# A change to a kernel

A Trainium2 kernel in raw Bass. Each change is traced through the code before it is run; then its result is given, and at the end why.

## The inputs

From the reference program:

~~~python
D_MODEL = 1024
BATCH = 1
SEQ = 512
DEPTH = 1
EPS = 1e-6
A_GROUPS = 8
A_GROUP_DIM = D_MODEL // A_GROUPS
A_WIDTH = A_GROUPS * A_GROUP_DIM
CHUNK = 128
B_HEADS = 8
B_HEAD_DIM = D_MODEL // 16
B_V_DIM = 2 * B_HEAD_DIM
QK_WIDTH = B_HEADS * 2 * B_HEAD_DIM
B_WIDTH = B_HEADS * B_V_DIM
Q_BLOCK = 128
IN_COLS = 2 * A_WIDTH + 2 * QK_WIDTH + B_WIDTH
N_GROUPS = 4
EXPERTS_PER_GROUP = 8
N_EXPERTS = N_GROUPS * EXPERTS_PER_GROUP
TOP_K = 2
D_EXPERT = D_MODEL // 4
MOE_BLOCK = 128
CHUNK_2 = 64
SB_BLOCK = 128
DN_HEADS = 4
DN_DK = 128
DN_DV = 128
DN_CONV = 4
SB_HEADS = 8
SB_DH = 64
DN_WIDTH = DN_HEADS * DN_DV
SB_WIDTH = SB_HEADS * SB_DH
N_BRANCH = 2
A_QKV1 = 2 * DN_HEADS * DN_DK + DN_WIDTH
A_Z1 = A_QKV1 + DN_WIDTH
A_B1 = A_Z1 + DN_HEADS
A_A1 = A_B1 + DN_HEADS
B_QKV1 = A_A1 + 3 * SB_WIDTH
B_Z1 = B_QKV1 + SB_WIDTH
G1 = B_Z1 + N_BRANCH * D_MODEL
PROJ_WIDTH = G1
_drawn_inputs = setup_inputs
def setup_inputs(seed=0):
    out = dict(first_inputs(seed))
    for name, value in second_inputs(seed + 1).items():
        if name != "x":
            out[name + "_2"] = value
    return out
def setup_inputs(seed=0):
    import zlib
    import numpy as np
    out = dict(_drawn_inputs(seed))
    spreads = {}
    factors = {'v_norm_g': 3.841,
     'b_s': 3.051,
     'q_norm_g': 4.395,
     'k_norm_g': 2.943,
     'lambda_k1': 5.281,
     'lambda_q2': 5.657,
     'sub_norm_g': 4.047,
     'b_gate': 3.865,
     'b_rg': 6.009,
     'b_re': 4.889,
     'norm_gain_2': 5.877,
     'b_gate_2': 8.0,
     'dn_out_gain_2': 8.0,
     'sb_q_gain_2': 8.0,
     'sb_k_gain_2': 8.0}
    for name, (base, spread) in spreads.items():
        noise = np.random.default_rng([zlib.crc32(name.encode()), seed]).standard_normal(out[name].shape)
        drawn = base * np.exp(spread * noise) if base else spread * noise
        out[name] = __import__('jax').numpy.asarray(drawn.astype(out[name].dtype))
    for name, factor in factors.items():
        out[name] = (out[name] * factor).astype(out[name].dtype)
    return out
~~~

## The kernel

This version passes the check below. Parts that the changes do not touch are left out, as marked.

~~~python
import collections
from contextlib import ExitStack
import concourse.bass as bass
import concourse.mybir as mybir
F32 = mybir.dt.float32
F32R = mybir.dt.float32r
I32 = mybir.dt.int32
U32 = mybir.dt.uint32
ALU = mybir.AluOpType
ACT = mybir.ActivationFunctionType
AX_X = mybir.AxisListType.X
MUL, ADD, SUB, MAX, MIN = ALU.mult, ALU.add, ALU.subtract, ALU.max, ALU.min
P = 128
BANKS = 8
BANK = 512
EPS = 1e-6
NEG = -1.0e30
class Signal:
    def __init__(self, sem, step=1):
        self.sem, self.step, self.count, self.at, self.counting = sem, step, 0, {}, True
    def mark(self, *event):
        self.count += self.step
        if event:
            assert self.counting or self.at[event] >= self.count, event
            if self.counting:
                self.at[event] = self.count
        return self.sem, self.step
    def also(self, *event):
        if self.counting:
            self.at[event] = self.count
# ... lines 31 to 38 left out
    def wait_ge(self, sem, value):
        if value > self.past.get(sem.name, 0):
            self.past[sem.name] = value
            self.e.wait_ge(sem, value)
# ... lines 43 to 54 left out
class Banks:
    def __init__(self):
        self.of = {}
        self.begin()
    def begin(self):
        self.full, self.inside, self.before = collections.deque(range(BANKS)), [None] * BANKS, {}
    def take(self, key):
        b = self.full.popleft()
        self.before[key], self.inside[b], self.of[key] = self.inside[b], key, b
    def filled(self, key):
        self.full.append(self.of[key])
def build(nc, x, norm1_g, w_in, v_norm_g, w_s, b_s, q_norm_g, k_norm_g, lambda_q1, lambda_k1,
          lambda_q2, lambda_k2, sub_norm_g, w_up_a, w_up_b, w_gate, b_gate, w_out, norm2_g, w_rg,
          b_rg, w_re, b_re, w1, w3, w2, norm_gain_2, w_in_2, b_gate_2, conv_w_2, a_log_2,
# ... lines 69 to 74 left out
    KD = D // P
    HB = 4
# ... lines 77 to 81 left out
    NG, NE = w_rg.shape[2], w_re.shape[2]
    EPG = NE // NG
    DE = w1.shape[3]
    TOPK = 2
    CAP = 64
    DEPTH = 4
    EXTRA = (SEQ * TOPK) // (CAP + 1)
    NTILE = NE + EXTRA
# ... lines 90 to 113 left out
    W = sb("work", [P, 4, UNIT])
# ... lines 115 to 121 left out
    PS = ctx.enter_context(nc.psum_tensor("PS", [P, BANKS, BANK], F32))
# ... lines 123 to 158 left out
    for name, ap, n in (
# ... lines 160 to 167 left out
        column_loads.append((vrows[at:at + n, :], ap))
    for name, g in (("q1", q_norm_g), ("k1", k_norm_g), ("q2", sb_q_gain_2), ("k2", sb_k_gain_2)):
        at = column(name, g, 1)
        for half in range(2):
            column_loads.append((vrows[at:at + 1, 64 * half:64 * half + 64], g))
# ... lines 173 to 179 left out
    for name, v in (("lq1", lambda_q1), ("lk1", lambda_k1), ("lq2", lambda_q2), ("lk2", lambda_k2)):
        rows[name] = small(HD)[0:1, :]
        row_loads.append((rows[name], v))
    router_bias = small(NG + NE)[0:1, :]
    row_loads += [(router_bias[:, 0:NG], b_rg), (router_bias[:, NG:], b_re)]
    for name, v in (("alog", a_log_2), ("dtb", dt_bias_2)):
        rows[name] = small(DH)[0:1, :]
        row_loads.append((rows[name], v))
# ... lines 188 to 198 left out
    info = small(2, NTILE)[0:CAP]
# ... lines 200 to 209 left out
    xs = W[:, 0:2, :].rearrange("p a n -> p (a n)").rearrange("p (i d) -> p i d", i=NT)
    xw = W[:, 2:4, :].rearrange("p a n -> p (a n)").rearrange("p (i d) -> p i d", i=NT)
    x1 = m_all[:, :].rearrange("p (i d) -> p i d", i=NT)
    mg = m_all[:, :].rearrange("p (k n) -> p k n", k=KD)
    gate = W[:, 0:2, :].rearrange("p a n -> p (a n)").rearrange("p (k n) -> p k n", k=KD)
    gate_a = [y_plain[:, k // HB, HB + k % HB, :] for k in range(KD)]
    gate_b = W[:, 1:3, :].rearrange("p a n -> p (a n)").rearrange("p (k n) -> p k n", k=KD)
    h2t = W[:, 2:4, :].rearrange("p a n -> p (a n)").rearrange("p (k n) -> p k n", k=KD)
    merge_tmp = T[:, 4608:4608 + 2 * BANK].rearrange("p (a n) -> p a n", a=2)
    units, unit = [], {}
    def matrix(name, src, rows_, c0):
        unit[name] = len(units), rows_ // BANK
        for r in range(rows_ // BANK):
            units.append([(lambda a: a.rearrange("p (k n) -> p k n", k=HB),
# ... lines 224 to 234 stand in the diff
                       w2[0, n].rearrange("(p k) n -> p k n", k=2))])
    W_IN, W_G, W_IN2 = w_in[0], w_gate[0], w_in_2[0]
    B_A = 4 * NH
    QKV_B = B_A + NB
    Z_B = QKV_B + 3 * SBH * SBD
    G_2 = Z_B + SBH * SBD
    for b in range(2):
        matrix(("va", b), W_IN, D, D + BANK * b)
        matrix(("u", b), W_IN, D, BANK * b)
    for half in range(2):
        matrix(("q", half), W_IN, D, 2 * D + BANK * half)
        if half == 0:
            for b in range(2):
# ... lines 248 to 256 left out
    MOE = len(units)
# ... lines 258 to 262 left out
    TWO = len(units)
# ... lines 264 to 267 left out
    LATE = len(units)
    for b, name in enumerate(("qb", "kb", "vb")):
# ... lines 270 to 280 left out
    UNITS = len(units)
    raw_slot, split_slot, raw_prior, split_prior = {}, {}, {}, {}
    raw_in, split_in = {}, {}
    for j in range(UNITS):
        raw_slot[j] = j % NR if j < MOE + 2 else (j - MOE - 2) % (NR + LENT_RAW) if j < TWO else \
            (j - TWO) % NR if j < LATE else 0 if j < unit["g2a", 0][0] else (j - unit["g2a", 0][0]) % NR
# ... lines 287 to 292 left out
    def split_place(j):
        s = split_slot[j]
        if s < NS:
            return whi[:, s, :], wlo[:, s, :]
        if s == NS + 2:
            return tuple(a[:, HB:2 * HB, :].rearrange("p k n -> p (k n)") for a in (yhi, ylo))
        at = slice(HB * (s - NS), HB * (s - NS) + HB)
        return tuple(a[:, at, :].rearrange("p k n -> p (k n)") for a in (hthi, htlo))
    pe, ve, ac, po = (Signal(sem(f"{n}_done")) for n in ("tensor", "vector", "scalar", "pool"))
# ... lines 302 to 308 left out
    xg_got = [landing(f"tokens{i}") for i in range(DEPTH)]
# ... lines 310 to 312 left out
    ov_xg, ov_w, ov_y = (landing(f"over_{n}") for n in ("tokens", "weights", "rows"))
    signals = [pe, ve, ac, po, *x_got, vec_got, row_got, ba_got, ws_got, wr_got, xw_got, xn_put, x1_put, x2_got,
               out_put, *raw_got, *gate_put, *gate_got, *xg_got, yo_put, *x2_tile, ov_pe, ov_ve, ov_ac, ov_xg, ov_w, ov_y]
    bank = Banks()
    def inside(*key):
        return PS[:, bank.of[key] if not pe.counting else 0, :]
    def emptied(key):
        done = ("out", *(key or ()))
        return ve[done] if done in ve.at else ac[done] if done in ac.at else (pe.sem, 0)
# ... lines 322 to 349 left out
    both, is_place, val = tmp_(NT, NE), tmp_(2 * NT, CAP), tmp_(2 * NT, 2 * NTILE)
# ... lines 351 to 353 left out
    SG = W[0:CAP, 3, 512:512 + 2 * DE].rearrange("p (u n) -> p u n", u=2)
    HID = W[0:CAP, 3, 1024:1024 + 2 * DE].rearrange("p (u n) -> p u n", u=2)
    GHI = yhi[:, 0:2, :].rearrange("p u (k n) -> p u k n", k=KD)
    GLO = ylo[:, 0:2, :].rearrange("p u (k n) -> p u k n", k=KD)
# ... lines 358 to 363 left out
    osg = W[0:CAP, 3, D + BANK:D + BANK + DE]
    oht = W[:, 3, D + BANK + DE:D + BANK + DE + 2 * CAP].rearrange("p (k n) -> p k n", k=2)
    OVB = [PS[:, n, :] for n in range(4)]
# ... lines 367 to 377 left out
    S, vn = places.pop(0), places.pop(0)
# ... lines 379 to 401 left out
    def tensor(e):
        on = Waits(e)
        def fresh(*key):
            bank.take(key)
            on.wait_ge(*emptied(bank.before[key]))
            return PS[:, bank.of[key], :]
# ... lines 408 to 410 left out
        def passes(o, lh, ll, rh, rl, start, stop):
            e.matmul(o, lh, rh, start=start, stop=False)
            e.matmul(o, lh, rl, start=False, stop=False)
            return e.matmul(o, ll, rh, start=False, stop=stop)
        def normalise(tag):
            on.wait_ge(*po["ident"])
            on.wait_ge(*ve[tag, "xs"])
            for k in range(KD):
                ps = fresh(tag, k)
# ... lines 420 to 422 left out
                bank.filled((tag, k))
                if tag == "n2" and k:
                    router(k - 1)
        def normalise_by_tile(tag):
# ... lines 427 to 429 left out
            for i in range(NT):
                on.wait_ge(*(ve[tag, "xs", i] if i < NT - 1 else ac[tag, "xs", i]))
                for k in range(KD):
                    if i == 0:
                        on.wait_ge(*emptied(bank.before[tag, k]))
                    m = turn(PS[:, bank.of[tag, k], i * P:i * P + P], xs[:, i, k * P:k * P + P])
                    if i == NT - 1:
                        m.then_inc(*pe.mark(tag, k))
                        bank.filled((tag, k))
        def router(k):
            on.wait_ge(*wr_got["all"])
            on.wait_ge(*ve["out", "n2", k])
            e.matmul(PS[0:NG + NE, bank.of["logits",], :], wr[:, k, :], h2t[:, k, :], start=k == 0, stop=False)
        def halves(j):
            return (a.rearrange("p (k n) -> p k n", k=HB) for a in split_place(j))
        def part(name, b, kh, turned, hi, lo, ready=None, by_k=None):
            j0, n = unit[name, b]
            j, last = j0 + kh, kh == n - 1
            wh, wl = halves(j)
            for c in range(HB):
                cols, key = slice(c * P, c * P + P), (name, b, c)
                if kh == 0:
                    bank.take(key)
                ps = PS[:, bank.of[key], :]
                for k in range(HB):
                    kk = kh * HB + k
                    on.wait_ge(*ve["lo", j])
                    if ready:
                        on.wait_ge(*ready)
                    if kh == 0 and k == 0:
                        on.wait_ge(*emptied(bank.before[key]))
                    if by_k:
                        on.wait_ge(*by_k(kk))
                    if turned:
                        m = passes(ps, wh[:, k, cols], wl[:, k, cols], hi[:, kk, :], lo[:, kk, :],
                                   kk == 0, kk == n * HB - 1)
                    else:
                        m = passes(ps, hi[:, kk, cols], lo[:, kk, cols], wh[:, k, :], wl[:, k, :],
                                   kk == 0, kk == n * HB - 1)
                    if k == HB - 1 and last:
                        m.then_inc(*pe.mark(*key))
                        bank.filled(key)
                        if c == HB - 1:
                            pe.also("unit", j)
                    elif k == HB - 1 and c == HB - 1:
                        m.then_inc(*pe.mark("unit", j))
                    yield
        def product(name, b, turned, hi, lo, ready=None, by_k=None, first=0):
            for kh in range(first, unit[name, b][1]):
                for _ in part(name, b, kh, turned, hi, lo, ready, by_k):
                    pass
        def natural_in_steps(name, b, ready):
            j0, n = unit[name, b]
            parts = [tuple(halves(j0 + kh)) for kh in range(n)]
            kt = n * HB
            for c in range(HB):
                cols = slice(c * P, c * P + P)
                ps = fresh(name, b, c)
                for kk in range(kt):
                    wh, wl = parts[kk // HB]
                    on.wait_ge(*ve["lo", j0 + kk // HB])
                    on.wait_ge(*ready)
                    m = passes(ps, hthi[:, kk, cols], htlo[:, kk, cols], wh[:, kk % HB, :], wl[:, kk % HB, :],
                               kk == 0, kk == kt - 1)
                    if kk < kt - 1:
                        yield
                m.then_inc(*pe.mark(name, b, c))
                bank.filled((name, b, c))
                if c == HB - 1:
                    for kh in range(n):
                        pe.also("unit", j0 + kh)
# ... lines 501 to 503 left out
        ps = fresh("vectors")
        e.transpose(ps[:, 0:P], vrows[:, :], ident).then_inc(*pe.mark("vectors"))
        bank.filled(("vectors",))
        normalise_by_tile("n1")
        h_ready = ve["out", "n1", KD - 1]
        for b in range(2):
            product("va", b, False, hthi, htlo, by_k=lambda k: ve["out", "n1", k])
            if b == 0:
                on.wait_ge(*po["spatial"])
                for half in range(2):
                    ps = fresh("wst", half)
# ... lines 515 to 517 left out
                    bank.filled(("wst", half))
                    ps = fresh("bsb", half)
# ... lines 520 to 522 left out
                    bank.filled(("bsb", half))
            product("u", b, True, hthi, htlo, h_ready)
            vn_a = tiles(W[:, 0, :])
            for g in range(4):
                gg = b * 4 + g
                ps = fresh("z", gg)
# ... lines 529 to 534 left out
                bank.filled(("z", gg))
        def turn_block(tag, b, src, ready):
            on.wait_ge(*ready)
            s = tiles(src)
            for c in range(HB):
                ps = fresh("turned", tag, b, c)
# ... lines 541 to 543 left out
                bank.filled(("turned", tag, b, c))
        def scores(b, n):
            h, i = steps[n]
            w = P * (i + 1)
            for c in range(2):
                ps = fresh("scores", b, n, c)
# ... lines 550 to 553 left out
                bank.filled(("scores", b, n, c))
        def turn_weights(b, n):
            h, i = steps[n]
            ps = fresh("weights", b, n)
# ... lines 558 to 561 left out
            bank.filled(("weights", b, n))
        def times_v(b, n):
            h, i = steps[n]
            if i == 0:
                fresh("o", b, h)
            ps = PS[:, bank.of["o", b, h], :]
# ... lines 568 to 573 left out
            if i == NT - 1:
                bank.filled(("o", b, h))
        def finish(b, n):
# ... lines 577 to 579 left out
            ps = fresh("yb", b * 4 + h)
# ... lines 581 to 584 left out
            bank.filled(("yb", b * 4 + h))
        yb_ready = lambda k: ve["out", "yb", k]
        def beside_attention(half):
            for b in range(2):
                for kh in range(2):
                    yield from part(("ga", "gb")[half], b, kh, True, hthi, htlo, h_ready)
# ... lines 591 to 594 left out
        for half in range(2):
            product("q", half, False, hthi, htlo, h_ready, first=half)
            if half == 0:
                product("ua", 0, True, yhi, ylo, by_k=lambda k: ve["ya", k])
                ps = fresh("nlam")
                on.wait_ge(*ve["lam"])
                e.matmul(ps[:, 0:1], ones[0:1, :], lam3[0:1, :], start=True, stop=True).then_inc(*pe.mark("nlam"))
                bank.filled(("nlam",))
# ... lines 603 to 630 left out
        fresh("logits")
# ... lines 632 to 634 left out
        for i in range(NT):
            m = e.matmul(PS[0:NG + NE, bank.of["logits",], i * P:i * P + P], router_bias, ones[0:1, :], start=False,
                         stop=i == NT - 1)
        m.then_inc(*pe.mark("logits"))
        bank.filled(("logits",))
        ps = fresh("lg")
# ... lines 641 to 645 left out
        bank.filled(("lg",))
        ps = fresh("rank")
# ... lines 648 to 655 left out
        bank.filled(("rank",))
        ps = fresh("info")
        on.wait_ge(*ve["val"])
        for n in range(2 * NT):
            m = e.matmul(ps[0:CAP, 0:2 * NTILE], is_place[:, n, :], val[:, n, :], start=n == 0, stop=n == 2 * NT - 1)
        m.then_inc(*pe.mark("info"))
        bank.filled(("info",))
        def bring(n):
            ps = fresh("bring", n)
            pv = ps.rearrange("p (k n) -> p k n", k=KD)
            on.wait_ge(*xg_got[n % DEPTH][n])
            for k in range(KD):
                m = turn(pv[:, k, :], XG[:, n % DEPTH, k::KD])
            m.then_inc(*pe.mark("bring", n))
            bank.filled(("bring", n))
        def hand_over(n):
            ps = fresh("hidden", n)
            pv = ps[:, 0:2 * CAP].rearrange("p (k n) -> p k n", k=2)
            on.wait_ge(*ve["out", "up", n])
            for k in range(2):
# ... lines 676 to 696 stand in the diff
            for half in range(2):
                bank.take(("down", n, half))
            for half in range(2):
                cols, key = slice(half * BANK, half * BANK + BANK), ("down", n, half)
                on.wait_ge(*emptied(bank.before[key]))
                on.wait_ge(*ve["lo", j])
                on.wait_ge(*ve["out", "hidden", n])
                for k in range(2):
                    m = passes(PS[0:CAP, bank.of[key], :], HHI[:, u, k, :], HLO[:, u, k, :], wh[:, k, cols],
                               wl[:, k, cols], k == 0, k == 1)
                m.then_inc(*pe.mark(*key))
                bank.filled(key)
            pe.also("unit", j)
        bring(0)
# ... lines 711 to 720 stand in the diff
        v = e.value_load(ov_ids[0:1, EXTRA:EXTRA + 1], min_val=0, max_val=EXTRA)
        with e.If(v):
            more = Waits(e)
            more.wait_ge(*ve["experts"])
            more.wait_ge(*ac["experts"])
            more.wait_ge(*yo_put[NE - 1])
            for j in range(EXTRA):
                more.wait_ge(*ov_xg[j])
                pv = OVB[0].rearrange("p (k n) -> p k n", k=KD)
                for k in range(KD):
                    m = e.transpose(pv[:, k, :], oxg[:, k::KD], ident[0:CAP, 0:CAP])
                m.then_inc(*ov_pe.mark("bring", j))
                more.wait_ge(*ov_ve["tokens", j])
                more.wait_ge(*ov_w[j])
                for k in range(KD):
                    m = e.matmul(OVB[1][0:CAP, :], ogt[:, k, :], w13[:, :, k, :], start=k == 0, stop=k == KD - 1)
                m.then_inc(*ov_pe.mark("up", j))
                pv2 = OVB[0][:, 0:2 * CAP].rearrange("p (k n) -> p k n", k=2)
                more.wait_ge(*ov_ve["gated", j])
# ... lines 740 to 751 left out
        def to_natural(blk):
            for c in range(HB):
                ch = blk * HB + c
                ps = fresh("natural", ch)
# ... lines 756 to 759 left out
                bank.filled(("natural", ch))
# ... lines 761 to 764 left out
        ps = fresh("ba")
        on.wait_ge(*ve["ba split"])
        for k in range(KD):
            m = passes(ps[0:NB, :], wbah[:, k, :], wbal[:, k, :], hthi[:, k, :], htlo[:, k, :], k == 0, k == KD - 1)
        m.then_inc(*pe.mark("ba"))
        bank.filled(("ba",))
        ps = fresh("dta")
        e.matmul(ps[:, 0:DH], ones[0:1, :], rows["dtb"], start=True, stop=True)
        e.matmul(ps[:, DH:2 * DH], ones[0:1, :], rows["alog"], start=True, stop=True).then_inc(*pe.mark("dta"))
        bank.filled(("dta",))
        product("za", 0, True, hthi, htlo, h_ready)
        ps = fresh("bat")
# ... lines 777 to 780 left out
        bank.filled(("bat",))
        to_natural(2)
        product("zb", 0, True, hthi, htlo, h_ready)
        ps = fresh("sums")
# ... lines 785 to 795 left out
        bank.filled(("sums",))
        def turn4(i, name, src):
            ps = heads(fresh(name, i))
# ... lines 799 to 801 left out
            bank.filled((name, i))
        def mm4(i, name, l, r):
            ps = heads(fresh(name, i))
# ... lines 805 to 807 left out
            bank.filled((name, i))
        def delta_tile(i):
# ... lines 810 to 819 left out
            ps = fresh("decay", i)
            e.matmul(ps, ones, GR.rearrange("p h n -> p (h n)"), start=True, stop=True).then_inc(*pe.mark("decay", i))
            bank.filled(("decay", i))
# ... lines 823 to 825 left out
            mm4(i, "kk", kT_, kbT)
# ... lines 827 to 850 left out
            for c in range(2):
# ... lines 852 to 856 left out
                ps = heads(fresh(("kv", c), i))
# ... lines 858 to 862 left out
                bank.filled((("kv", c), i))
                ps = heads(fresh(("qS", c), i))
# ... lines 865 to 870 left out
                bank.filled((("qS", c), i))
# ... lines 872 to 893 left out
        def delta_output():
            on.wait_ge(*ve["O"])
            for h in range(DH):
                ps = fresh("ya2", h)
# ... lines 898 to 900 left out
                bank.filled(("ya2", h))
        def product_around(name, b, hi, lo, ready, early):
            j0, n = unit[name, b]
            for c in range(HB):
                bank.take((name, b, c))
            for kh in range(2):
                j = j0 + kh
                wh, wl = halves(j)
                for c in range(HB):
                    key = name, b, c
                    on.wait_ge(*ve["lo", j])
                    on.wait_ge(*ready)
                    if kh == 0:
                        on.wait_ge(*emptied(bank.before[key]))
                    for k in range(HB):
                        kk, cols = kh * HB + k, slice(c * P, c * P + P)
                        m = passes(PS[:, bank.of[key], :], hi[:, kk, cols], lo[:, kk, cols], wh[:, k, :],
                                   wl[:, k, :], kk == 0, kk == KD - 1)
                    if kh:
                        m.then_inc(*pe.mark(*key))
                        bank.filled(key)
                    elif c == HB - 1:
                        m.then_inc(*pe.mark("unit", j))
                if kh == 0:
                    early()
            pe.also("unit", j)
# ... lines 927 to 929 left out
        def stick_scores(h, j):
            R = slice(64 * (h % 2), 64 * (h % 2) + 64)
            ps = fresh("stick", h, j)
# ... lines 933 to 936 left out
        def stick_weights(h, j):
            u, ps = h % 2, PS[:, bank.of["stick", h, j], :]
# ... lines 939 to 946 left out
            bank.filled(("stick", h, j))
        def stick_values(h):
            u, pair = h % 2, h // 2
            if u == 0:
                fresh("stick out", pair)
            o3 = tiles(PS[:, bank.of["stick out", pair], :])
# ... lines 953 to 960 left out
            if u:
                bank.filled(("stick out", pair))
        def stick_out(pair):
            ps = fresh("yb2", pair)
# ... lines 965 to 968 left out
            bank.filled(("yb2", pair))
# ... lines 970 to 991 left out
    def vector(e):
        on = Waits(e)
        tt, ts, stt = e.tensor_tensor, e.tensor_scalar, e.scalar_tensor_tensor
        t_at[0] = TEMPORARIES
        next_unit = [0]
        def settle():
            on.wait_ge(*ve.now())
        def red(o, a, op, neg=False):
            return e.tensor_reduce(o, a, AX_X, op, negate=neg)
        def split():
            j = next_unit[0]
            next_unit[0] += 1
            hi, lo = split_place(j)
            on.wait_ge(*ac["hi", j])
            tt(lo, raw_place(j), as_f32(hi), SUB).then_inc(*ve.mark("lo", j))
# ... lines 1007 to 1011 left out
        def inverse_root(tag, n):
# ... lines 1013 to 1015 left out
            stt(h, y, -0.5, y, MUL, MUL).then_inc(*ve.mark())
# ... lines 1017 to 1019 left out
            stt(r, h, 1.5, y, ADD, MUL).then_inc(*ve.mark())
            return r
        def normalise(tag, gains, before=()):
# ... lines 1023 to 1025 left out
            ve.also("inverse", tag)
# ... lines 1027 to 1029 left out
            ve.also(tag, "xs")
            for b in before:
                b()
            for k in range(KD):
# ... lines 1034 to 1036 left out
                else:
                    on.wait_ge(*ac["hi", tag, k])
                    stt(htlo[:, k, :], inside(tag, k), gains[:, k:k + 1], as_f32(hthi[:, k, :]), MUL,
# ... lines 1040 to 1058 left out
        for b in range(2):
# ... lines 1060 to 1072 left out
            for g in range(4):
# ... lines 1074 to 1079 left out
                stt(tiles(tmp), tiles(inside("z", gg)), gv[:, gg:gg + 1],
# ... lines 1081 to 1084 left out
                tt(tmp, tmp, ut[:, g, :], MUL).then_inc(*ve.mark("gated", gg))
# ... lines 1086 to 1088 left out
        for n, (a, c) in enumerate((("lq1", "lk1"), ("lq2", "lk2"))):
# ... lines 1090 to 1093 left out
        ve.also("lam sums")
# ... lines 1095 to 1124 left out
        def combine(b, n):
# ... lines 1126 to 1135 left out
            stt(S_[:, u, 0, 0:w], S_[:, u, 0, 0:w], sm[:, 4:5], S_[:, u, 1, 0:w], MUL, ADD).then_inc(
# ... lines 1137 to 1149 left out
        def finish(b, n):
# ... lines 1151 to 1155 left out
            stt(ylo[:, hh, :], inside("yb", hh), sg8, as_f32(yhi[:, hh, :]), MUL, SUB).then_inc(
# ... lines 1157 to 1162 left out
        for half in range(2):
# ... lines 1164 to 1166 left out
            if half:
# ... lines 1168 to 1170 left out
                ve.also("first merged 1")
# ... lines 1172 to 1201 left out
        ve.also("attention")
# ... lines 1203 to 1223 left out
        ve.also("merge end")
# ... lines 1225 to 1272 left out
        stt(el2, oh1, NEG, el, MUL, ADD).then_inc(*ve.mark())
# ... lines 1274 to 1287 left out
        for n, oh in enumerate((oh1, oh2)):
# ... lines 1289 to 1300 left out
        for m in range(2, SEQ // CAP):
            settle()
            stt(xtra, cnt, float(CAP * m), xtra, ALU.is_gt, ADD).then_inc(*ve.mark())
# ... lines 1304 to 1346 left out
        on.wait_ge(*po["tokens"])
# ... lines 1348 to 1355 left out
        for n in range(2):
            of = slice(n * NT, (n + 1) * NT)
            tt(val[:, of, 0:NTILE], is_tile[:, of], bc(tok_f, [P, NT, NTILE]), MUL).then_inc(*ve.mark())
        tt(val[:, :, NTILE:], is_tile, bc(wt.rearrange("p a b -> p (a b)"), [P, 2 * NT, NTILE]), MUL).then_inc(
            *ve.mark("val"))
        on.wait_ge(*pe["info"])
        e.tensor_copy(info.rearrange("p c n -> p (c n)"), inside("info")[0:CAP, 0:2 * NTILE]).then_inc(
            *ve.mark("out", "info"))
        beyond = tmp_(NTILE)[0:CAP, :]
        settle()
        ts(beyond, info[:, 0, :], 0.0, float(2 * SEQ), ALU.is_equal, MUL).then_inc(*ve.mark())
        settle()
        stt(idx[:, :], info[:, 0, :], -1.0, beyond, ADD, ADD).then_inc(*ve.mark("idx"))
        ovf, ovn = tmp_(EXTRA, NE), tmp_(EXTRA)
        tt(ovf, incl.unsqueeze(1).broadcast_to([P, EXTRA, NE]), bc(count_up[:, 0:EXTRA], [P, EXTRA, NE]),
           ALU.is_le).then_inc(*ve.mark())
        settle()
        red(ovn, ovf, ADD).then_inc(*ve.mark())
        settle()
        ts(ovn, ovn, float(NE - 1), None, MIN).then_inc(*ve.mark())
        settle()
# ... lines 1377 to 1388 stand in the diff
            u = n % 2
# ... lines 1390 to 1412 stand in the diff
                hidden(n)
                if next_unit[0] < TWO:
                    split()
        ve.also("experts")
        settle()
        v = e.value_load(ov_ids[0:1, EXTRA:EXTRA + 1], min_val=0, max_val=EXTRA)
        with e.If(v):
            more = Waits(e)
            more.wait_ge(*ac["experts"])
            more.wait_ge(*yo_put[NE - 1])
            for j in range(EXTRA):
                more.wait_ge(*ov_pe["bring", j])
                tt(ogt, OVB[0].rearrange("p (k n) -> p k n", k=KD), bc(g2p, [P, KD, CAP]), MUL).then_inc(
                    *ov_ve.mark("tokens", j))
                more.wait_ge(*ov_ac["sigmoid", j])
                tt(osg, osg, OVB[1][0:CAP, 0:DE], MUL).then_inc(*ov_ve.mark())
                more.wait_ge(*ov_ve.now())
                stt(osg, osg, info[:, 1, NE + j:NE + j + 1], OVB[1][0:CAP, DE:2 * DE], MUL, MUL).then_inc(
                    *ov_ve.mark("gated", j))
# ... lines 1432 to 1463 left out
        def silu(ch):
            on.wait_ge(*ac["conv sigmoid", ch])
            a = CV[:, ch % HB, :]
            tt(a, a, SGB[:, ch % 2, :], MUL).then_inc(*ve.mark("silu", ch))
        for blk in range(3):
# ... lines 1469 to 1471 left out
            for c in range(HB):
# ... lines 1473 to 1478 left out
                for k in range(LEAD):
                    settle()
                    stt(a, UB[:, u, k:k + SEQ], cw[:, ch, k:k + 1], a, MUL, ADD).then_inc(*ve.mark())
                ve.also("conv", ch)
                left.append(ch)
                while len(left) > (c < HB - 1):
                    silu(left.pop(0))
        def silu_gate(name, dst):
            for c in range(HB):
                on.wait_ge(*ac[name, "sigmoid", c])
# ... lines 1489 to 1500 left out
        stt(gl, gl, 0.0, ab, MAX, ADD).then_inc(*ve.mark())
        settle()
        stt(gl, gl, -1.0, ea.unsqueeze(1).broadcast_to([P, NT, DH]), MUL, MUL).then_inc(*ve.mark("gl"))
# ... lines 1504 to 1516 left out
        ve.also("lengths")
# ... lines 1518 to 1520 left out
        ve.also("tiles clear")
# ... lines 1522 to 1526 left out
        def delta_tile(i):
# ... lines 1528 to 1546 left out
            on.wait_ge(*pe["kk", i])
            on.wait_ge(*ac["decay", i])
            tt(MT, heads(inside("kk", i)), dec, MUL).then_inc(*ve.mark("out", "kk", i))
# ... lines 1550 to 1562 left out
            for l in range(1, LEVELS):
# ... lines 1564 to 1579 left out
                ve.also("out", ("TT", l), i)
# ... lines 1581 to 1584 left out
            for c in range(2):
# ... lines 1586 to 1600 left out
                ve.also("out", ("kv", c), i)
                yield
        finished = set()
        def chain(first):
            for i in range(first, NT, 2):
# ... lines 1606 to 1610 left out
                ve.also("finished", i)
# ... lines 1612 to 1641 left out
        ve.also("chains")
# ... lines 1643 to 1650 left out
        ve.also("O")
        for h in range(DH):
# ... lines 1653 to 1655 left out
            stt(tmp2[:, h % 2, :], inside("ya2", h), dng, ZA[:, h, :], MUL, MUL).then_inc(*ve.mark("out", "ya2", h))
            on.wait_ge(*ac["ya2 hi", h])
            tt(ylo[:, h, :], tmp2[:, h % 2, :], as_f32(yhi[:, h, :]), SUB).then_inc(*ve.mark("ya2", h))
        ve.also("delta out")
# ... lines 1660 to 1667 left out
        def stick_softplus(h, j):
# ... lines 1669 to 1674 left out
            stt(s_, inside("stick", h, j)[:, 0:w], 0.0, L_[:, li % 4, 0:w], MAX, ADD).then_inc(*ve.mark("l", li))
# ... lines 1676 to 1690 left out
        ve.also("stick end")
# ... lines 1692 to 1701 left out
        ve.also("first merged")
# ... lines 1703 to 1706 left out
        for b in range(2):
# ... lines 1708 to 1710 left out
            for c in range(HB):
# ... lines 1712 to 1715 left out
                ve.also("out", "out", b, c)
    def scalar(e):
        on = Waits(e)
        next_unit, table = [0], [None]
        def settle():
            on.wait_ge(*ac.now())
# ... lines 1722 to 1726 left out
        def act(o, i, f, bias=0.0, scale=1.0, accum_out=None):
            need = {ACT.Exp: LOGS, ACT.Ln: LOGS, ACT.Sigmoid: "sigmoid_and_others"}.get(f)
            if need:
                use(need)
            if accum_out is None:
                return e.activation(o, i, f, bias=bias, scale=scale)
            return e.activation(o, i, f, bias=bias, scale=scale, accum_out=accum_out)
        def split():
            j = next_unit[0]
            next_unit[0] += 1
            hi, _ = split_place(j)
            on.wait_ge(*raw_got[raw_slot[j]][j])
            if split_prior[j] is not None:
                on.wait_ge(*pe["unit", split_prior[j]])
            if split_slot[j] >= NS and split_prior[j] is None:
                on.wait_ge(*pe["info"])
            act(hi, raw_place(j), ACT.Copy).then_inc(*ac.mark("hi", j))
# ... lines 1744 to 1749 left out
        def normalise(tag, gains, ready, before=()):
# ... lines 1751 to 1755 left out
            ac.also("squares", tag)
# ... lines 1757 to 1768 left out
        def natural_block(name, b, dst, squares, free=()):
# ... lines 1770 to 1778 left out
            ac.also("squares", name, b)
# ... lines 1780 to 1787 left out
        for b in range(2):
# ... lines 1789 to 1795 left out
            for c in range(HB):
                on.wait_ge(*pe["u", b, c])
                if b:
                    on.wait_ge(*ve["gated", G_A // 2 - 1])
                act(ut[:, c, :], inside("u", b, c), ACT.Copy).then_inc(*ac.mark("out", "u", b, c))
            for g in range(4):
                gg = b * 4 + g
                on.wait_ge(*ve["gated", gg])
# ... lines 1804 to 1806 left out
        def gates(name, bias, c0, ready):
            for b in range(2):
                split()
                split()
                for c in range(HB):
# ... lines 1812 to 1815 left out
                    act(gate[:, k, :], inside(name, b, c), ACT.Sigmoid, bias=bias[:, c0 + k:c0 + k + 1]).then_inc(
# ... lines 1817 to 1833 left out
        def exponentials(b, n):
# ... lines 1835 to 1841 left out
            ac.also("exp", b, n)
# ... lines 1843 to 1878 left out
        for half in range(2):
# ... lines 1880 to 1888 left out
            if half:
                for k in range(KD):
                    act(gate_a[k], gate_a[k], ACT.Sigmoid, bias=bg[:, k:k + 1]).then_inc(*ac.mark("gate a", k))
# ... lines 1892 to 1900 left out
            turn_block("q", half, W[:, 1, :], gq8["q1"], [ve["gains"], ve["gated", G_A - 1]])
# ... lines 1902 to 1926 left out
        ac.also("attention")
        for k in range(KD):
            on.wait_ge(*gate_got[k // HB][k // HB])
            act(gate_b[:, k, :], gate_b[:, k, :], ACT.Sigmoid, bias=bg[:, KD + k:KD + k + 1]).then_inc(
# ... lines 1931 to 1935 left out
                for c in range(HB):
                    k = b * HB + c
                    on.wait_ge(*ve[event, "sum", k])
                    on.wait_ge(*free)
                    act(hthi[:, k, :], mg[:, k, :], ACT.Copy).then_inc(*ac.mark(event, "hi", k))
        merge_second(2, "merged", pe["gb", 1, HB - 1])
        for b in range(2):
            split()
            split()
        normalise("n2", g2, lambda i: ve["out", "wo", 1, i])
        on.wait_ge(*ve["ex"])
        act(ex, ex, ACT.Exp).then_inc(*ac.mark("ex"))
        on.wait_ge(*ve["p2"])
        act(p2, p2, ACT.Exp).then_inc(*ac.mark("p2"))
        def bring(n):
            on.wait_ge(*ve["out", "bring", n])
            if n > 1:
                on.wait_ge(*pe["up", n - 2])
            act(GHI[:, n % 2], HF, ACT.Copy).then_inc(*ac.mark("tokens hi", n))
        def hand_over(n):
            on.wait_ge(*pe["hidden", n])
# ... lines 1957 to 1963 stand in the diff
        def down(n):
            u = n % 2
            if n > 1:
                on.wait_ge(*yo_put[n - 2])
            for half in range(2):
                cols = slice(half * BANK, half * BANK + BANK)
                on.wait_ge(*pe["down", n, half])
                act(YO[:, u, cols], inside("down", n, half)[0:CAP, :], ACT.Copy).then_inc(
                    *ac.mark("out", "down", n, half))
        bring(0)
# ... lines 1974 to 1989 stand in the diff
                down(n - 1)
        ac.also("experts")
        on.wait_ge(*ve["overflow"])
        v = e.value_load(ov_ids[0:1, EXTRA:EXTRA + 1], min_val=0, max_val=EXTRA)
        with e.If(v):
            more = Waits(e)
            more.wait_ge(*ve["experts"])
            more.wait_ge(*yo_put[NE - 1])
            for j in range(EXTRA):
                more.wait_ge(*ov_pe["up", j])
                e.activation(osg, OVB[1][0:CAP, 0:DE], ACT.Sigmoid).then_inc(*ov_ac.mark("sigmoid", j))
            more.wait_ge(*ov_y[EXTRA - 1])
        use(LOGS)
        split()
# ... lines 2004 to 2010 left out
        def silu(ch):
# ... lines 2012 to 2014 left out
            act(SGB[:, ch % 2, :], CV[:, ch % HB, :], ACT.Sigmoid).then_inc(*ac.mark("conv sigmoid", ch))
        for blk in range(3):
# ... lines 2017 to 2021 left out
            for c in range(HB):
# ... lines 2023 to 2027 left out
                left.append(ch)
# ... lines 2029 to 2033 left out
        def silu_gate(name, free):
            for c in range(HB):
                on.wait_ge(*pe[name, 0, c])
                on.wait_ge(*(ve["out", name, 0, c - 2] if c > 1 else free(c)))
                act(SGB[:, c % 2, :], inside(name, 0, c), ACT.Sigmoid).then_inc(*ac.mark(name, "sigmoid", c))
# ... lines 2039 to 2041 left out
        act(beta, ba[:, :, 0:DH], ACT.Sigmoid).then_inc(*ac.mark("beta"))
# ... lines 2043 to 2060 left out
        ac.also("tiles clear")
# ... lines 2062 to 2108 left out
        def beside_steps():
            before = None
            for name in ("qb", "kb"):
                dst = tiles(beside_nat[name])
                for c in range(HB):
# ... lines 2114 to 2118 left out
                    else:
                        on.wait_ge(*ve["lo", LATE - 2])
# ... lines 2121 to 2191 left out
        for k in range(KD):
            ac.also("merged2", "gate", k)
# ... lines 2194 to 2196 left out
    def gpsimd(e):
        on = Waits(e)
        def settle():
            on.wait_ge(*po.now())
# ... lines 2201 to 2220 left out
        e.iota(toki, pattern=[[P, NT]], base=1, channel_multiplier=1).then_inc(*po.mark("tokens"))
# ... lines 2222 to 2248 left out
        with e.If(v):
# ... lines 2250 to 2253 left out
            for j in range(EXTRA):
                if j:
                    more.wait_ge(*ov_y[j - 1])
                of = idx[:, NE + j:NE + j + 1]
                e.indirect_dma_start(out=oxg, out_offset=None, in_=xn_dram,
                                     in_offset=bass.IndirectOffsetOnAxis(ap=of, axis=0), bounds_check=SEQ - 1,
                                     oob_is_err=False).then_inc(*ov_xg.mark(j))
                more.wait_ge(*ov_ve["down", j, 1])
                e.indirect_dma_start(out=x2_dram, out_offset=bass.IndirectOffsetOnAxis(ap=of, axis=0), in_=oxg,
# ... lines 2263 to 2269 left out
    def sync(e):
        on = Waits(e)
        def load(j):
            if raw_prior[j] is not None and raw_prior[j] < LATE <= j and raw_slot[j]:
                on.wait_ge(*pe["turned", "kb" if raw_slot[j] == 2 else "qb", 0, HB - 1])
            elif raw_prior[j] is not None:
                on.wait_ge(*ve["lo", raw_prior[j]])
            elif raw_slot[j] >= NR:
                on.wait_ge(*ve["overflow"])
                on.wait_ge(*pe["info"])
            for place, src in units[j]:
# ... lines 2281 to 2286 left out
        vec_got.also("all")
# ... lines 2288 to 2292 left out
        row_got.also("all")
# ... lines 2294 to 2297 left out
        for j in range(NR + NS, unit["ub", 0][0] + NR):
# ... lines 2299 to 2309 left out
        first_out = unit["wo", 0][0]
        for j in range(unit["ub", 0][0] + NR, first_out + NR):
# ... lines 2312 to 2319 left out
        x1_put.also("all")
# ... lines 2321 to 2326 left out
        with e.If(v):
# ... lines 2328 to 2331 left out
            for j in range(EXTRA):
# ... lines 2333 to 2335 left out
                for dst, src in ((w13[:, 0], w1), (w13[:, 1], w3), (wdn, w2)):
# ... lines 2337 to 2378 left out
INPUTS = ("x", "norm1_g", "w_in", "v_norm_g", "w_s", "b_s", "q_norm_g", "k_norm_g", "lambda_q1",
          "lambda_k1", "lambda_q2", "lambda_k2", "sub_norm_g", "w_up_a", "w_up_b", "w_gate", "b_gate",
          "w_out", "norm2_g", "w_rg", "b_rg", "w_re", "b_re", "w1", "w3", "w2", "norm_gain_2",
          "w_in_2", "b_gate_2", "conv_w_2", "a_log_2", "dt_bias_2", "dn_out_gain_2",
          "sb_q_gain_2", "sb_k_gain_2", "w_up_a_2", "w_up_b_2", "w_out_2")
def kernel(**inputs):
# ... lines 2385 to 2389 left out
    for name in INPUTS:
        a = np.ascontiguousarray(inputs[name])
        arrays[f"in_{name}"] = a
        args.append(nc.dram_tensor(f"in_{name}", a.shape, mybir.dt.from_np(a.dtype),
                                   kind="ExternalInput").ap())
    shape = inputs["x"].shape
    args.append(nc.dram_tensor("result", shape, F32, kind="ExternalOutput").ap())
# ... lines 2397 to 2399 left out
~~~

## The check

Each version is built for the chip and then run in the instruction-level simulator with its race detector on. The run must end, and the outputs must be finite and agree with the reference within bounds. A version can fail by a data race, a semaphore race, a deadlock, NaN or inf, wrong values, a read of memory that it has not written, or a refusal by the build. The simulator fills memory that was never written with NaN and refuses most reads of bytes that still belong to an earlier tile. The race detector takes semaphore waits and drains, with what follows from them, as order. Queue order serves between TensorE's matmuls and transposes, except in the row-tile case below; on another engine it does not order a compute instruction's write after an earlier compute instruction's read, whatever the distance. It also counts as data races, when nothing orders them, two engines on one PSUM bank and 32-partition quadrant, reads included; two matmuls from different row tiles of one tiling mode into one bank and quadrant; and two Pool instructions in which different Q7 cores both read or both write the same 16 partitions, the cores being counted from each operand's start partition. A wait on an engine's compute instruction covers its earlier compute instructions. Most reads of SBUF or PSUM bytes last written under another tensor's name are refused, padding included.

## Change 1, to the kernel above

~~~diff
--- before.py
+++ after.py
@@ -224,11 +224,9 @@
                            src[r * BANK:(r + 1) * BANK, c0:c0 + BANK].rearrange("(k p) n -> p k n", p=P))])
     def expert_up(n):
         unit["up", n] = len(units), 2
-        for kh in range(2):
-            units.append([
-                (lambda a, j=j: a.rearrange("p (j k f) -> p j k f", j=2, k=HB)[:, j],
-                 w[0, n].rearrange("(p k) f -> p k f", k=KD)[:, HB * kh:HB * kh + HB, :])
-                for j, w in enumerate((w1, w3))])
+        for w in (w1, w3):
+            units.append([(lambda a: a.rearrange("p (k f) -> p k f", k=KD),
+                           w[0, n].rearrange("(p k) f -> p k f", k=KD))])
     def expert_down(n):
         unit["down", n] = len(units), 1
         units.append([(lambda a: a.rearrange("p (k n) -> p k n", k=2),
@@ -676,21 +674,20 @@
                 m = turn(pv[:, k, :], HID[:, n % 2, k::2])
             m.then_inc(*pe.mark("hidden", n))
             bank.filled(("hidden", n))
-        def up(n):
-            u, j0 = n % 2, unit["up", n][0]
-            ps = fresh("up", n)
-            for kh in range(2):
-                j = j0 + kh
-                wh, wl = (a.rearrange("p (j k f) -> p j k f", j=2, k=HB) for a in split_place(j))
-                on.wait_ge(*ve["lo", j])
-                on.wait_ge(*ve["tokens", n])
-                for k in range(HB):
-                    kk = kh * HB + k
-                    m = passes(ps[0:CAP, :], GHI[:, u, kk, :], GLO[:, u, kk, :], wh[:, :, k, :], wl[:, :, k, :],
-                               kk == 0, kk == KD - 1)
-                m.then_inc(*pe.mark("unit", j))
-            pe.also("up", n)
-            bank.filled(("up", n))
+        def up(n, a):
+            u, j = n % 2, unit["up", n][0] + a
+            if a == 0:
+                fresh("up", n)
+            ps = PS[0:CAP, bank.of["up", n], a * DE:(a + 1) * DE]
+            wh, wl = (s.rearrange("p (k f) -> p k f", k=KD) for s in split_place(j))
+            on.wait_ge(*ve["lo", j])
+            on.wait_ge(*ve["tokens", n])
+            for k in range(KD):
+                m = passes(ps, GHI[:, u, k, :], GLO[:, u, k, :], wh[:, k, :], wl[:, k, :], k == 0, k == KD - 1)
+            m.then_inc(*pe.mark("unit", j))
+            if a:
+                pe.also("up", n)
+                bank.filled(("up", n))
         def down(n):
             u, j = n % 2, unit["down", n][0]
             wh, wl = (a.rearrange("p (k n) -> p k n", k=2) for a in split_place(j))
@@ -711,10 +708,12 @@
         for n in range(NE + 1):
             if n + 1 < NE:
                 bring(n + 1)
+            if n < NE:
+                up(n, 0)
             if n:
                 hand_over(n - 1)
             if n < NE:
-                up(n)
+                up(n, 1)
             if n:
                 down(n - 1)
         on.wait_ge(*ve["overflow"])
@@ -1377,12 +1376,13 @@
         e.tensor_copy(ov_ids[:, 0:EXTRA], ovn).then_inc(*ve.mark())
         e.tensor_copy(ov_ids[:, EXTRA:EXTRA + 1], incl[:, NE - 1:NE]).then_inc(*ve.mark("overflow"))
         def bring(n):
-            u = n % 2
             on.wait_ge(*pe["bring", n])
             on.wait_ge(*xn_put["all"])
             settle()
             tt(HF, inside("bring", n).rearrange("p (k n) -> p k n", k=KD), bc(g2p, [P, KD, CAP]), MUL).then_inc(
                 *ve.mark("out", "bring", n))
+        def low_tokens(n):
+            u = n % 2
             on.wait_ge(*ac["tokens hi", n])
             tt(GLO[:, u], HF, as_f32(GHI[:, u]), SUB).then_inc(*ve.mark("tokens", n))
         def hand_over(n):
@@ -1390,23 +1390,31 @@
             on.wait_ge(*ac["hidden hi", n])
             tt(HLO[:, u], inside("hidden", n)[:, 0:2 * CAP].rearrange("p (k n) -> p k n", k=2), as_f32(HHI[:, u]),
                SUB).then_inc(*ve.mark("out", "hidden", n))
+        def gated(n):
+            u = n % 2
+            on.wait_ge(*ac["sigmoid", n])
+            tt(SG[:, u, :], SG[:, u, :], inside("up", n)[0:CAP, 0:DE], MUL).then_inc(*ve.mark())
         def hidden(n):
-            u, ps = n % 2, inside("up", n)
-            on.wait_ge(*ac["sigmoid", n])
-            tt(SG[:, u, :], SG[:, u, :], ps[0:CAP, 0:DE], MUL).then_inc(*ve.mark())
-            settle()
-            stt(HID[:, u, :], SG[:, u, :], info[:, 1, n:n + 1], ps[0:CAP, DE:2 * DE], MUL, MUL).then_inc(
+            u = n % 2
+            on.wait_ge(*pe["up", n])
+            settle()
+            stt(HID[:, u, :], SG[:, u, :], info[:, 1, n:n + 1], inside("up", n)[0:CAP, DE:2 * DE], MUL, MUL).then_inc(
                 *ve.mark("out", "up", n))
         bring(0)
+        low_tokens(0)
         for _ in range(LENT_SPLIT):
             split()
         for n in range(NE + 1):
             if n + 1 < NE:
                 bring(n + 1)
+            if 2 <= n < NE:
+                split()
+            if n + 1 < NE:
+                low_tokens(n + 1)
+            if n < NE:
+                gated(n)
             if n:
                 hand_over(n - 1)
-            if 2 <= n < NE:
-                split()
             if n < NE:
                 if next_unit[0] < TWO:
                     split()
@@ -1957,7 +1965,7 @@
             act(HHI[:, n % 2], inside("hidden", n)[:, 0:2 * CAP].rearrange("p (k n) -> p k n", k=2),
                 ACT.Copy).then_inc(*ac.mark("hidden hi", n))
         def gate_hidden(n):
-            on.wait_ge(*pe["up", n])
+            on.wait_ge(*pe["unit", unit["up", n][0]])
             if n > 1:
                 on.wait_ge(*pe["hidden", n - 2])
             act(SG[:, n % 2, :], inside("up", n)[0:CAP, 0:DE], ACT.Sigmoid).then_inc(*ac.mark("sigmoid", n))
@@ -1974,16 +1982,17 @@
         for _ in range(LENT_SPLIT):
             split()
         for n in range(NE + 1):
+            if 2 <= n < NE:
+                split()
             if n + 1 < NE:
                 bring(n + 1)
+            if n < NE:
+                gate_hidden(n)
             if n:
                 hand_over(n - 1)
-            if 2 <= n < NE:
-                split()
             if n < NE:
                 if next_unit[0] < TWO:
                     split()
-                gate_hidden(n)
                 if next_unit[0] < TWO:
                     split()
             if n:
~~~

### Trace

1. Hunks in order.
   - `expert_up`: two units per expert, now w1 whole and then w3 whole, each viewed `(k f)` with k=KD=8. DE=256, so a unit is 8·256=2048 columns, as before (2·4·256).
   - Tensor `up(n, a)`: one half of the columns per call, bank `("up", n)`, partitions 0:64, columns `a*DE:(a+1)*DE`. It marks `("unit", j)`.
   - Tensor loop: `up(n,0)`, `hand_over(n-1)`, `up(n,1)`, `down(n-1)`.
   - Vector: `bring` is divided into `bring` and `low_tokens`; `hidden` is divided into `gated` (SG, columns 0:DE) and `hidden`. The loop is reordered.
   - Scalar `gate_hidden`: it waits on the first unit instead of `pe["up", n]`. The loop is reordered, with the split at the top.

2. `expert_up` shapes. Destination `[128, 8, 256]`; source `w[0, n].rearrange("(p k) f -> p k f", k=KD)` is `[128, 8, 256]`. In `up`, `wh[:, k, :]` is `[128, 256]` and GHI `[:, u, k, :]` is `[128, 64]`, so the output is 64×256. The row order p·8+k is the one `XG[:, n % DEPTH, k::KD]` gives the tokens. The layouts agree. The overflow path uses its own `w13` and is not touched.

3. Accumulation. Does the second half's `start=True` spoil the first? DE=256 and a bank holds 512 fp32 words, so both halves lie in one bank. The Trainium skill's PSUM page says that a `first_mm` matmul clears written bits over the bank's written quadrants and leaves the data. The first group has issued all 24 of its matmuls before the second group's first one, and matmuls keep program order on TensorE. The values in columns 0:256 survive, so the numbers are right.

4. Bank bookkeeping. `fresh("up", n)` takes at a=0, and `bank.filled(("up", n))` comes at a=1, after hidden(n-1) was taken and filled. In the steady state the queue's eight entries just before up(n), from the tail, are bring(n+1), down(n-2,1), down(n-2,0), up(n-1), hidden(n-2), bring(n), down(n-3,1), down(n-3,0). So up(n) receives the bank of down(n-3,0), which ScalarE emptied in its iteration n-2. Hidden(n-1) receives down(n-3,1). No cycle arises, and the two banks differ.

5. Signals. `m.then_inc(*pe.mark("unit", j))` runs once per half. After a=1, `pe.also("up", n)` equals the second unit's count, so `hidden`'s wait on `pe["up", n]` covers both halves. `gate_hidden` waits on `pe["unit", unit["up", n][0]]`, the first half only. Its operand is `inside("up", n)[0:CAP, 0:DE]`, which that half has finished. As bytes, the read is complete.

6. As banks: what orders ScalarE's read against TensorE's writes in `up(n, 1)`? Take n=0. TensorE: `bring(1)`, `up(0,0)`, no hand_over because `if n:` is false, then `up(0,1)`. The waits in `up(0,1)` are `on.wait_ge(*ve["lo", j])` with j=j0+1, and `on.wait_ge(*ve["tokens", n])`, already met. ScalarE is released by the last matmul of `up(0,0)`: `act(SG[:, n % 2, :], inside("up", n)[0:CAP, 0:DE], ACT.Sigmoid)`. TensorE at that time writes columns 256:512 of the same bank, partitions 0:64, quadrants 0 and 1. Only the `lo` wait could stand between them.

7. Can `ve["lo", j0+1]` imply that the sigmoid is over? That would need VectorE to split that unit after `gated(0)`, the instruction that waits on `ac["sigmoid", 0]`, or ScalarE to make its `hi` after the sigmoid. VectorE runs `bring(0)`, `low_tokens(0)`, then `for _ in range(LENT_SPLIT): split()`, all before the loop. The value of LENT_SPLIT is on a line left out. `split_place` has slots NS, NS+1 (the halves of hthi) and a separate case `s == NS + 2`, which makes three lent slots. All wo units must be split before wo is multiplied, so the split counter is at MOE or later when these lent splits begin. With three, MOE, MOE+1 and MOE+2 are split before the loop, up(0)'s second unit among them. So `lo` for that unit precedes `gated(0)`; ScalarE too makes its `hi` before its loop, ahead of the sigmoid, and `lo` carries no order.

8. A middle trip checks this independently. Counting three units before the loop, iterations 0 and 1 add two each, giving seven before n=2. On this count the second up unit of expert 2, offset 6 = 3·2, is already among them, so before `gated(2)`. At n=3: ten before, with the second up unit of expert 3, offset 9 = 3·3, among them. So in each trip the needed `lo` comes before `gated(n)` on VectorE, and its `hi` before `gate_hidden(n)` on ScalarE. A larger head start only makes it earlier.

9. Does `hand_over(n-1)` order it for n≥1? Tensor's version waits on `ve["out", "up", n-1]`, marked by `hidden(n-1)` in VectorE's previous trip, before `gated(n)`. Its bank wait concerns an older bank. Nothing in it waits for the sigmoid of n. The last trip with an up, n=NE-1=31, has the same sequence. In n=32 no `up` is issued.

10. The VectorE read is a second pair: `gated(n)` waits on `ac["sigmoid", n]` and reads `inside("up", n)[0:CAP, 0:DE]` without `pe["up", n]`. It too may run while `up(n, 1)` writes that bank. `hidden(n)` does wait on `pe["up", n]`, and the next user of the bank waits on `("out", "up", n)`; those two are ordered. The sigmoid and `gated` are ordered with each other.

11. The skill's PSUM page counts a TensorE write with a ScalarE or VectorE read on one bank and quadrant as a collision even at disjoint columns, and says the hardware neither arbitrates nor stalls. Disjoint column ranges therefore do not close the pair.

12. Remaining places. HF: VectorE's `bring(n+1)` writes it after `low_tokens(n)`, which waited on `ac["tokens hi", n]`; `settle()` covers the vector's own read. GHI `[u]`: ScalarE's `bring(n+1)` waits on `pe["up", n-1]`, both halves, and GLO follows from `ac["tokens hi", n+1]`. SG and HID `[u]`: `gate_hidden(n)` waits on `pe["hidden", n-2]`, which followed `hidden(n-2)`. `hidden` settles after `gated`. These hold.

13. Deadlock. ScalarE's top split comes before `bring(n+1)`, and VectorE's matching split comes after its `bring(n+1)`, which needs nothing from ScalarE in that trip. `gated(n)` needs the sigmoid, then `up(n,0)`, then tokens n and `lo` from before. `hidden(n)` needs `up(n,1)`, whose `lo` came earlier and whose preceding hand_over needs `hidden(n-1)`. No cycle appears. The slot table behind `split_prior` is left out and gives no evidence either way.

14. Forecast. Shapes, values and progress look sound. The fault is the bank shared by `up(n, 1)`'s writes and the sigmoid's read, followed by `gated`'s, unordered from n=0. The race detector should report the PSUM bank conflict between TensorE and ScalarE.

Verdict before the run: it fails with a data race (chance of passing: 4 in 100).

### Result

The version failed with a data race.

~~~text
PsumBankConflict: PSUM bank conflict (core 0): Activation READ(PS) and the earlier PE WRITE(PS) both use PSUM bank 0, partitions 0-31, and nothing orders them: the earlier instruction is PE instruction #2450 and engine Activation is only synchronized with PE instructions through #2426.
Prior Instruction I-3422 :  PE Matmult out=[dt.float32@PS_set+256:[[4096, 64], [1, 256]]] in=[dt.float32r@whi_set+3840:[[4096, 128], [1, 256]], dt.float32r@ylo_set+448:[[4096, 128], [1, 64]]] start_tensor_calc=False stop_tensor_calc=True tile_size=(128, 64) tile_position=(0, 0)  update:S[tensor_done]++1
Current Instruction I-12489 : ACT Activation out=[dt.float32@work_set+6656:[[8192, 64], [1, 256]]] in=[dt.float32@PS_set:[[4096, 64], [1, 256]], 0, 1, 0] func=ActivationFunctionType.Sigmoid  update:S[scalar_done]++1
~~~

## Trying a fix

Step 6 found this: PE write #2450, `PS_set+256`, is the last of the 24 matmuls in `up(0, 1)`; Activation, synchronized through #2426, reads bank 0 at column 0. Step 10's `gated` read shares the fault. Giving w1's half its own bank preserves the early sigmoid.

~~~diff
--- before.py
+++ after.py
@@ -677,7 +677,6 @@
         def up(n, a):
             u, j = n % 2, unit["up", n][0] + a
-            if a == 0:
-                fresh("up", n)
-            ps = PS[0:CAP, bank.of["up", n], a * DE:(a + 1) * DE]
+            key = ("up w3" if a == 0 else "up", n) if False else (("up", n) if a else ("up w1", n))
+            ps = fresh(*key)[0:CAP, a * DE:(a + 1) * DE]
             wh, wl = (s.rearrange("p (k f) -> p k f", k=KD) for s in split_place(j))
             on.wait_ge(*ve["lo", j])
@@ -688,5 +687,5 @@
             if a:
                 pe.also("up", n)
-                bank.filled(("up", n))
+            bank.filled(key)
         def down(n):
             u, j = n % 2, unit["down", n][0]
@@ -1394,5 +1393,5 @@
             u = n % 2
             on.wait_ge(*ac["sigmoid", n])
-            tt(SG[:, u, :], SG[:, u, :], inside("up", n)[0:CAP, 0:DE], MUL).then_inc(*ve.mark())
+            tt(SG[:, u, :], SG[:, u, :], inside("up w1", n)[0:CAP, 0:DE], MUL).then_inc(*ve.mark("out", "up w1", n))
         def hidden(n):
             u = n % 2
@@ -1969,5 +1968,5 @@
             if n > 1:
                 on.wait_ge(*pe["hidden", n - 2])
-            act(SG[:, n % 2, :], inside("up", n)[0:CAP, 0:DE], ACT.Sigmoid).then_inc(*ac.mark("sigmoid", n))
+            act(SG[:, n % 2, :], inside("up w1", n)[0:CAP, 0:DE], ACT.Sigmoid).then_inc(*ac.mark("sigmoid", n))
         def down(n):
             u = n % 2
~~~

The sigmoid and `gated` read a bank that `up(n, 1)` never writes, and its next user waits for `gated`. Each full trip now takes six banks of eight: `up(n, 1)` inherits the bank of `gated(n-1)`, the second `down(n-1)` that of `hidden(n-1)`, so no cycle appears. The 32 extra takes rotate eight banks four whole times, leaving later placement unchanged. A hidden fault in the left-out slot table remains the main risk. Chance of passing: 88 in 100.

The patched version passed the check.

The run confirms that the patch cures the reported conflict; it was not run on a chip. The early sigmoid and the reordered loops stay, at the cost of one more bank per expert. `gated` moved with it, though no run tested that hunk alone. In the `key` line, `if False else` leaves a dead branch naming `"up w3"`; `key = ("up" if a else "up w1", n)` would say the same. The forecast's "later placement unchanged" holds against the kernel before change 1. It does not hold against change 1, where `up` was filled after `hidden` and the queue's order differed.

## Why change 1 failed

The deciding rule is that two engines may use one PSUM bank and 32-partition quadrant only in order, reads included. The check states it, and the Trainium skill's PSUM page says that disjoint columns collide too. The kernel before the change was protected by `on.wait_ge(*pe["up", n])`, met only after both halves. On a chip, overlapping accesses would raise `PSUM_COLLISION` and give wrong reads (not run).

The trace in hindsight. Step 6 decided it, and steps 7 to 9 removed the only waits that might have ordered the pair.

Recounted and right: 24 matmuls per half (step 3), the eight queue entries (step 4).

VectorE's queue puts the needed `lo` before `gated(n)`; the race needs only that it does not wait for the sigmoid.

Steps 7 and 8 rested on a likely value of three for `LENT_SPLIT`, whose line is left out; the message's missing order agrees without proving the count.

Step 10's second pair is real by the code though not reported; the patched version lacks it, since `gated` reads a bank that `up(n, 1)` does not write. That version keeps the reordered loops and passes, which supports step 13's finding of no deadlock and settles its doubt about the left-out slot table for this check.

To carry over. When a wait is narrowed so that a reader starts after part of a matmul product, check which PSUM bank the remaining part still writes: finished columns do not help if the other columns share the bank and quadrant and nothing orders the read against their writes.
